# A change to a kernel

A Trainium2 kernel in Tile. Each change is traced through the code before it is run; then its result is given, and at the end why.

## The inputs

From the reference program:

~~~python
D_MODEL = 1024
BATCH = 1
SEQ = 256
DEPTH = 1
GRID_W = 64
CTX_LEN = 256
HEAD_DIM = 64
N_Q_HEADS = 8
N_KV_HEADS = 2
Q_GROUP = N_Q_HEADS // N_KV_HEADS
ATT_Q_W = N_Q_HEADS * HEAD_DIM
ATT_KV_W = N_KV_HEADS * HEAD_DIM
Q_BLOCK = 128
ROPE_THETA = 10000.0
ROPE_AXIS_DIM = HEAD_DIM // 2
HY_W = D_MODEL // 4
HY_ORDER = 2
HY_SHORT = 3
HY_BANDS = 16
HY_EMB = 2 * HY_BANDS + 1
HY_FFN = 64
HY_DECAY_TARGET = 1e-2
HY_DECAY_SHORT_PCT = 0.3
HY_DECAY_LONG_PCT = 1.5
FN_GROUPS = 4
FN_GROUP_W = D_MODEL // 16
FN_W = FN_GROUPS * FN_GROUP_W
MIX_W = ATT_Q_W + HY_W + FN_W
N_BRANCH = 3
OFF_Q = 0
OFF_K = OFF_Q + ATT_Q_W
OFF_V = OFF_K + ATT_KV_W
OFF_HY = OFF_V + ATT_KV_W
OFF_FN = OFF_HY + (HY_ORDER + 1) * HY_W
OFF_GATE = OFF_FN + FN_W
IN_W = OFF_GATE + N_BRANCH * D_MODEL
N_EXPERTS = 16
EXPERT_FF = 2 * D_MODEL
CAPACITY_FACTOR = 2
EPS = 1e-6
DEPTH_2 = 2
PLE_DIM = 256
D_MIX = D_MODEL
MLA_HEADS = 8
MLA_NOPE = 64
MLA_ROPE = 32
MLA_V = 64
Q_LORA = 256
KV_LORA = 128
def setup_inputs(seed=0):
    out = dict(first_inputs(seed))
    for name, value in second_inputs(seed + 1).items():
        if name != "x":
            out[name + "_2"] = value
    return out
def setup_inputs(seed=0):
    import zlib
    import numpy as np
    out = dict(_drawn_inputs(seed))
    spreads = {}
    factors = {'norm1_g': 5.089,
     'norm2_g': 5.782,
     'q_gain': 8.0,
     'k_gain': 8.0,
     'hy_short_b': 6.568,
     'hy_f_b1': 5.246,
     'hy_f_b2': 4.217,
     'hy_f_freq': 8.0,
     'q_norm_2': 7.341,
     'kv_norm_2': 3.752,
     'group_out_norm_2': 3.273}
    for name, (base, spread) in spreads.items():
        noise = np.random.default_rng([zlib.crc32(name.encode()), seed]).standard_normal(out[name].shape)
        drawn = base * np.exp(spread * noise) if base else spread * noise
        out[name] = jnp.asarray(drawn.astype(out[name].dtype))
    for name, factor in factors.items():
        out[name] = (out[name] * factor).astype(out[name].dtype)
    return out
~~~

## The kernel

This version passes the check below. Parts that the changes do not touch are left out, as marked.

~~~python
import math
from contextlib import ExitStack, nullcontext
import numpy as np
import concourse.bass as bass
import concourse.tile as tile
from concourse import mybir
from concourse._compat import with_exitstack
from concourse.masks import make_identity
F32 = mybir.dt.float32
F32R = mybir.dt.float32r
I32 = mybir.dt.int32
AF = mybir.ActivationFunctionType
OP = mybir.AluOpType
AX = mybir.AxisListType
PSUM = bass.MemoryType.PSUM
D = 1024
S = 256
KD = D // 128
EPS = 1e-6
NE = 16
# ... lines 21 to 28 left out
def _constants():
# ... lines 30 to 32 left out
    inv = 10000.0 ** (-np.arange(0, 32, 2, dtype=f64) / 32)
    ang = np.concatenate([(t // 64)[:, None] * inv, (t % 64)[:, None] * inv], axis=1)
# ... lines 35 to 53 left out
    frn = fr.copy()
    frn[:, 0] = nyq
    c["k_dft"] = np.concatenate([fr, fi, fi0[:, :128], frn[:, :128]], axis=1)
    gr, gi = 2.0 * fr.T / 512, 2.0 * fi0.T / 512
    gr[0] = 1.0 / 512
    gi[0] = nyq / 512
    c["k_idft"] = np.concatenate([gr, gi], axis=0)
    w = np.arange(64, dtype=f64)
    aw = 2.0 * math.pi * np.mod(np.outer(w, w), 64) / 64
    bd = np.zeros((128, 256))
    for g in range(2):
        bd[64 * g:64 * g + 64, 64 * g:64 * g + 64] = np.cos(aw)
        bd[64 * g:64 * g + 64, 128 + 64 * g:128 + 64 * g + 64] = np.sin(aw)
    c["k_bd"] = bd
    an = 2.0 * math.pi * np.mod(np.outer(t, t), 256) / 256
    c["k_cs"] = np.concatenate([np.cos(an) / 128, -np.sin(an) / 128], axis=1)
    d = t[:, None] - t[None, :]
    c["k_caus"] = np.where(d >= 0, 0.0, NEG)
    n = ((d >= 0) & (d <= 128)).astype(f64)
    n += (d >= 0) & (np.mod(d, 4) == 0) & (d <= 512)
    n += (d >= 0) & (np.mod(d, 16) == 0) & (d <= 2048)
    c["k_lnn"] = np.where(n > 0, 8.0 * np.log(np.maximum(n, 1.0)), NEG)
    inv_m = 10000.0 ** (-np.arange(0, 32, 2, dtype=f64) / 32)
    inv_d = 10000.0 ** (-np.arange(0, 64, 2, dtype=f64) / 64)
    c["k_inv"] = np.concatenate([inv_m, inv_d])[None, :]
    return {k: np.ascontiguousarray(v, dtype=np.float32) for k, v in c.items()}
def _split_2pi():
    rest, parts = 2.0 * math.pi, []
    for _ in range(3):
        e = math.floor(math.log2(rest))
        q = 2.0 ** (e - 10)
        p = math.floor(rest / q) * q
        parts.append(p)
        rest -= p
    parts.append(rest)
    return parts
class Builder:
    def __init__(self, ctx, tc, A, out, dbg=None, upto=99):
        self.ctx, self.tc, self.nc, self.A, self.out = ctx, tc, tc.nc, A, out
        self.dbg = dbg or (lambda *a: None)
        self.upto = upto
    def bcast_rows(self, ap_row, n):
        return bass.AP(tensor=ap_row.tensor, offset=ap_row.offset, ap=[[0, 128], [1, n]])
    def ring_tile(self):
        self.nload += 1
        n = self.nload % self.nring
        return self.ring[:, 2048 * n:2048 * n + 2048]
# ... lines 101 to 107 stand in the diff
                self.round = list(self.eslots)
            pool, tag, n, size = self.round.pop(0)
# ... lines 110 to 116 stand in the diff
            if opened:
                (src, key), i, opened = opened, 1, None
            else:
                opened = src, key = blocks.pop(0)
                i = 0
            self.nc.sync.dma_start(t[:, :2048], src[:, i])
            yield key, i, t[:, :2048]
    def shift(self, stack, n, side=None):
        kw = {"side": side} if side else {}
        stack.enter_context(self.tc.tile_pool(name="shift", bufs=1, **kw)).tile([128, n], F32, name="shift")
    def slot(self, i, nm, dt=F32):
        return self.M.tile([128, 2048], dt, name=nm, tag="x%d" % i)
    def mark(self, name):
        self.dbg("mark:" + name, None)
    def load(self, view, src):
        t = self.ring_tile()
        n = 1
        for x in view:
            n *= x
        v = t[:, :n]
        if len(view) == 2:
            v = v.rearrange("p (a b) -> p a b", a=view[0])
        self.nc.sync.dma_start(v, src)
        return v
    def load_cols(self, w, c0, n=256):
        return self.load([KD, n], w[:, c0:c0 + n].rearrange("(k p) n -> p k n", p=128))
    def load_rows(self, w, r0):
        return self.load([2, D], w[r0:r0 + 256, :].rearrange("(a p) n -> p a n", p=128))
    def mm3(self, out, lw, rw, start, stop, skip=False):
        mm = self.nc.tensor.matmul
        mm(out, lw[0], rw[0], start=start, stop=False, skip_group_check=skip)
        mm(out, lw[0], rw[1], start=False, stop=False, skip_group_check=skip)
        mm(out, lw[1], rw[0], start=False, stop=stop, skip_group_check=skip)
    def rstd(self, pool, ss, n, width, tag="rs"):
        nc = self.nc
        r = pool.tile([128, n], F32, name=tag, tag=tag)
        nc.scalar.activation(r, ss, AF.Sqrt, bias=self.eps, scale=1.0 / width)
        nc.vector.reciprocal(r, r)
        return r
    def sumsq(self, pool, junk, src, n_out=1, tag="ss"):
        nc = self.nc
        s = pool.tile([128, 1], F32, name=tag, tag=tag)
        nc.scalar.activation(junk, src, AF.Square, accum_out=s)
        return s
    def sin_reduced(self, pool, r, x, shape, tag):
        nc = self.nc
        k = pool.tile(shape, F32, name=tag, tag=tag)
# ... lines 164 to 171 left out
    def run(self):
        nc, tc, ctx, A = self.nc, self.tc, self.ctx, self.A
        self.nload, self.nring = -1, RING_FIRST
        self.ring = ctx.enter_context(tc.tile_pool(name="ring", bufs=1)).tile([128, 2048 * RING], F32, name="wt")
        P = self.P = ctx.enter_context(tc.tile_pool(name="persist", bufs=1))
# ... lines 177 to 182 left out
        self.pw_dram = nc.dram_tensor("ple_scratch", (2, S, D), F32).ap()
        self.x1 = P.tile([128, 2, D], F32, name="x1")
        ab = self.ab = ExitStack()
        self.M = ctx.enter_context(tc.tile_pool(name="moe_in", bufs=1, side="right"))
        self.back = self.M.tile([128, 4, 256], F32, name="back")
        self.g2b = self.M.tile([128, D], F32, name="g2b")
        with ExitStack() as st:
            self.first_mixer(st)
        self.G = ctx.enter_context(tc.tile_pool(name="gains", bufs=1))
        self.pgu = ctx.enter_context(tc.tile_pool(name="c_gu", bufs=2, space=PSUM))
        self.pac = ctx.enter_context(tc.tile_pool(name="c_acc", bufs=2, space=PSUM))
        self.ptr = ctx.enter_context(tc.tile_pool(name="c_tr", bufs=2, space=PSUM))
        if self.upto >= 2:
            with ExitStack() as st:
                self.moe(st)
        ab.close()
        if self.upto < 3:
            return
        with ExitStack() as st:
            self.second(st)
    def first_mixer(self, st):
        nc, tc, A = self.nc, self.tc, self.A
        P, M, ident = self.P, self.M, self.ident
        L = st.enter_context(tc.tile_pool(name="a_long", bufs=1))
        WS = ExitStack()
        self.shift(WS, 56)
        self.ws = [(WS.enter_context(tc.tile_pool(name="a_ws", bufs=3)), 3)]
        self.nws = -1
        SX = ExitStack()
        LX = SX.enter_context(tc.tile_pool(name="a_tok", bufs=1, side="right"))
        S2 = ExitStack()
        L2 = S2.enter_context(tc.tile_pool(name="a_mid", bufs=1))
        pp = st.enter_context(tc.tile_pool(name="a_po", bufs=1, space=PSUM))
        pt = st.enter_context(tc.tile_pool(name="a_pt", bufs=2, space=PSUM))
        pm = st.enter_context(tc.tile_pool(name="a_ps", bufs=5, space=PSUM))
        T = nc.tensor.transpose
        mm = nc.tensor.matmul
        def mps(name="mm"):
            return pm.tile([128, 512], F32, name=name, tag="mm")
# ... lines 222 to 232 left out
        at = _ROWS[1]
        nc.sync.dma_start(rows[:_ROWS[0]], A["rows"])
        E = st.enter_context(ExitStack())
        E2 = E.enter_context(tc.tile_pool(name="a_ctx", bufs=1))
        EA = E.enter_context(ExitStack())
        E1 = EA.enter_context(tc.tile_pool(name="a_early", bufs=1))
# ... lines 239 to 260 left out
        g1b = self.back.rearrange("p a b -> p (a b)")
        g2b = self.g2b
        mod_ps = {}
        def mod_step(g, k):
            if k == 0:
                mod_ps[g] = mps("mod")
            ps = mod_ps[g]
            w = self.load([2048], A["w_mod"][0, k * 128:(k + 1) * 128, g * 2048:(g + 1) * 2048])
            for j in range(4):
                last = mm(ps[32 * j:32 * j + 32, :], cst[:, k].rearrange("p a b -> p (a b)"),
                          w[:, 512 * j:512 * j + 512], start=(k == 0), stop=(k == KD - 1), skip_group_check=True)
# ... lines 272 to 274 left out
        def mod_finish(g):
            ps = mod_ps[g]
            sb = L.tile([128, 512], F32, name="modsb", tag="modsb")
            nc.vector.tensor_copy(sb, ps)
# ... lines 279 to 286 left out
            if g > 0:
                j0, gb = (0, g1b) if g == 1 else (2, g2b)
                for c in range(2):
                    pb = mps()
                    mm(pb, ident[:, 32 * (j0 + c):32 * (j0 + c) + 1].to_broadcast([128, 128]), sb, start=True, stop=True)
                    nc.vector.tensor_tensor(gb[:, 512 * c:512 * c + 512], pb, gb[:, 512 * c:512 * c + 512], op=OP.add)
        def norm_T(src, dst, scaled):
            for h in range(2):
                xn = scaled(h)
                s = self.sumsq(L, xn, src[:, h])
                r = self.rstd(L, s, 1, D)
# ... lines 298 to 304 left out
        def affine(i, src, hi, lo):
            for k in range(KD):
                sc, sh = aff[:, k, i:i + 1], modc[:, k, i:i + 1]
                nc.scalar.activation(hi[:, k], src[:, k], AF.Identity, bias=sh, scale=sc)
                nc.vector.tensor_scalar(src[:, k], src[:, k], sc, sh, op0=OP.mult, op1=OP.add)
                if k % 2:
                    ks = slice(k - 1, k + 1)
# ... lines 312 to 314 left out
        norm_T(x, xT, lambda h: E1.tile([128, D], F32, name="xn", tag="xn"))
# ... lines 316 to 335 left out
        wq_raw = [self.load_cols(w_in, 256 * i) for i in range(2)]
# ... lines 337 to 343 left out
        cx = E2.tile([128, 2, D], F32, name="cx", tag="c0")
        for h in range(2):
            nc.sync.dma_start(cx[:, h], csrc[:, h])
        nc.sync.dma_start(g1b, self.bcast_rows(A["b_mod"][0, 2048:3072], D))
        nc.sync.dma_start(g2b, self.bcast_rows(A["b_mod"][0, 5120:6144], D))
# ... lines 349 to 351 left out
        for i in range(2):
            p = mps()
            mm(p[:64, :256], wl, rhs, start=True, stop=True)
# ... lines 355 to 362 left out
        for h in range(2):
            for d in range(2):
                p = mps()
                mm(p, hf[:, 1, 128 * h:128 * h + 128], w3[:, 512 * d:512 * d + 512], start=True, stop=True)
# ... lines 367 to 373 left out
        for i, (dst, tab, c0, pmi) in enumerate(((spA[:, 0], dft, 0, 0), (spA[:, 1], dft, 128, 0), (spB[:, 0], dftn, 0, 1),
                                                 (spB[:, 1], dft, 384, 1), (spD, dftn, 128, 0))):
            p = mps()
            with tc.issue_after(mod_last.ins) if i > 1 else nullcontext():
                for h in range(2):
                    mm(p, tab[:, h, c0:c0 + 128], fpm[:, h, pmi], start=(h == 0), stop=(h == 1))
# ... lines 380 to 385 left out
        for j in range(4):
            mm(p[:, j:j + 1], hsum[:, 128 * j:128 * j + 128], self.ones[:, :1], start=True, stop=True)
        hinv = L2.tile([128, 4], F32, name="hinv")
        nc.vector.reciprocal(hinv, p[:, :4])
# ... lines 390 to 401 left out
        EA.close()
        def by_k(w):
            return [self.wsplit(w[:, 4 * i:4 * i + 4], (4, 256), off=32) for i in range(2)]
        def tok_major(out, src, h, pieces):
            hs = slice(128 * h, 128 * h + 128)
            for k in range(KD):
                w2 = pieces[k // 4]
# ... lines 409 to 420 left out
        HN = st.enter_context(ExitStack())
        H1 = HN.enter_context(tc.tile_pool(name="a_heads", bufs=1))
# ... lines 423 to 453 left out
        for i in range(2):
            pieces = by_k(wq_raw[i])
            for j in range(2):
                for h in range(2):
                    hs = slice(128 * h, 128 * h + 128)
                    for k in range(4 * j, 4 * j + 4):
                        self.mm3(pq[h][:, 256 * i:256 * i + 256], (xh[:, k, hs], xl[:, k, hs]),
                                 (pieces[j][0][:, k % 4], pieces[j][1][:, k % 4]), k == 0, k == KD - 1, skip=True)
        for h in range(2):
            n = head_norm(pq[h].rearrange("p (g d) -> p g d", g=8), 8)
            o = rope(n, 8, h, 0)
            hs = slice(128 * h, 128 * h + 128)
# ... lines 466 to 475 left out
        cn = E2.tile([128, 2, D], F32, name="cn", tag="c1")
# ... lines 477 to 481 left out
        pieces = by_k(self.load_cols(w_in, 512))
        for src, isx in (((xh, xl), True), ((ch, cl), False)):
            for h in range(2):
                p = mps()
                tok_major(p[:, :256], src, h, pieces)
# ... lines 487 to 498 left out
                bs = slice(128 * b, 128 * b + 128)
# ... lines 500 to 502 left out
        HN.close()
        E.close()
        self.dbg("vv", vv)
        self.mark("hyc")
        LB = st.enter_context(ExitStack())
        B = LB.enter_context(tc.tile_pool(name="a_late", bufs=1))
        BX = SX.enter_context(tc.tile_pool(name="a_branch", bufs=1, side="right"))
# ... lines 510 to 513 left out
        for i in range(3):
            hyu = B.tile([128, 2, 258], F32, name="hyu", tag="hyu", bufs=1)
            nc.gpsimd.memset(hyu, 0.0)
            feat_major(self.load_cols(w_in, 768 + 256 * i),
# ... lines 518 to 525 left out
        feat_major(self.load_cols(w_in, 1536), lambda p: nc.scalar.activation(fu, p, AF.Copy))
        bh = BX.tile([128, KD, 256], F32R, name="bh")
        bl = BX.tile([128, KD, 256], F32R, name="bl")
        def split_to(k0, k1, src, cols_=slice(None)):
# ... lines 530 to 532 left out
        def gate(c, br):
            g_ = BX.tile([128, 2, 256], F32, name="gate", tag="gate", bufs=4)
            feat_major(self.load_cols(w_in, 1792 + 1024 * br + 256 * c),
# ... lines 536 to 539 left out
        def att_scores(n):
            h, i = divmod(n, 4)
            at_e[n] = []
            for g in range(2):
                p = mps()
                q = qs[:, 4 * g + i, 128 * h:128 * h + 128]
                mm(p, q, kh[:, g], start=True, stop=False)
                mm(p, q, kl[:, g], start=False, stop=True)
# ... lines 548 to 552 left out
                nc.scalar.activation(e, p, AF.Exp, bias=m, scale=0.125, accum_out=s)
                nc.vector.reciprocal(s, s)
                nc.vector.tensor_scalar(e, e, s, None, op0=OP.mult)
                at_e[n].append(e)
        def att_values(n):
# ... lines 558 to 567 left out
            for b in range(4):
                for g in range(2):
                    mm(po[64 * g:64 * g + 64, 128 * i:128 * i + 128], vv[:, b, g], PT[:, n % 2, b, g],
                       start=(b == 0), stop=(b == 3), skip_group_check=True)
            if i == 3:
                split_to(0, 4, po.rearrange("p (i n) -> p i n", i=4), slice(128 * h, 128 * h + 128))
        z = u[:, 0:2]
        hz = {}
        def hy_forward(o):
# ... lines 577 to 583 left out
            for f in range(2):
                p = mps()
                for ri in range(2):
                    for h in range(2):
                        c0 = 256 * ri + 128 * f
                        mm(p[:, 256 * ri:256 * ri + 256], dft[:, h, c0:c0 + 128], zt[:, h], start=(h == 0), stop=(h == 1))
# ... lines 590 to 598 left out
        def hy_inverse(o):
            zs = hz[o]
            p = mps()
            for c in range(2):
                for f in range(4):
                    mm(p[:, 256 * c:256 * c + 256], zs[:, f, 128 * c:128 * c + 128], idft[:, f], start=(f == 0), stop=(f == 3))
# ... lines 605 to 611 left out
        def fourier():
            fv = B.tile([128, 2, 2, 256], F32, name="fv", tag="t4k")
            for c in range(2):
                p = mps()
                for h in range(2):
                    mm(p[:, 256 * h:256 * h + 256], fu[:, c, 128 * h:128 * h + 128], bd, start=True, stop=True)
                nc.scalar.activation(fv[:, :, c], p.rearrange("p (h n) -> p h n", h=2), AF.Copy)
            p = mps()
            for c in range(2):
                for i in range(4):
                    h, ri = i // 2, i % 2
                    mm(p[:, 256 * c:256 * c + 256], fv[:, h, c, 128 * ri:128 * ri + 128], cs[:, h, ri], start=(i == 0), stop=(i == 3))
            split_to(6, 8, p.rearrange("p (c n) -> p c n", c=2))
        gates0 = []
        def fill_gate():
            gates0.append(gate(0, len(gates0)))
# ... lines 628 to 641 left out
        LB.close()
        S2.close()
        WS.close()
        B = st.enter_context(tc.tile_pool(name="a_router", bufs=1))
        RS = ExitStack()
        RT = RS.enter_context(tc.tile_pool(name="a_route", bufs=1))
        WS = ExitStack()
        self.ws = [(WS.enter_context(tc.tile_pool(name="a_ws2", bufs=3)), 3)]
        wb = A["w_branch"][0]
        mT = [self.slot(a, "mT%d" % a, F32R).rearrange("p (k n) -> p k n", k=KD) for a in range(2)]
        for c in range(4):
            self.mark("branch%d" % c)
            gts = gates0
            if c:
                gts = []
                for br in range(3):
                    gts.append(gate(c, br))
# ... lines 659 to 661 left out
            for g in range(2):
                src = bass.AP(tensor=wb.tensor, offset=wb.offset + g * 256 * D + 256 * c, ap=[[D, 64], [64 * D, 4], [1, 256]])
# ... lines 664 to 681 left out
        SX.close()
# ... lines 683 to 685 left out
        WX = ExitStack()
        self.ws.append((WX.enter_context(tc.tile_pool(name="a_ws3", bufs=3, side="right")), 3))
# ... lines 688 to 693 left out
        for k in range(KD):
            mm(p[:, :16], modc[:, 24 + k, 0:1].to_broadcast([128, 128]), wr[:, k], start=(k == 0), stop=(k == KD - 1))
        lgc = B.tile([128, 16], F32, name="lgc")
        nc.vector.tensor_copy(lgc, p[:, :16])
        both = B.tile([128, 2, 8], F32, name="both")
# ... lines 699 to 701 left out
        for i in range(2):
            for b in range(2):
                mm(p[64 * b:64 * b + 64, 8 * i:8 * i + 8], ident.rearrange("p (q i) -> p i q", i=2)[:, i], both[:, :, b::2],
                   start=True, stop=True, skip_group_check=True)
# ... lines 706 to 711 left out
        acc = [[mps("wo") for c in range(2)] for h in range(2)]
        def out_mms(k, h):
            hs = slice(128 * h, 128 * h + 128)
            for c in range(2):
                cs_ = slice(512 * c, 512 * c + 512)
                self.mm3(acc[h][c], (mT[0][:, k, hs], mT[1][:, k, hs]), (wo[k][0][:, cs_], wo[k][1][:, cs_]), k == 0, k == KD - 1)
        def router(h):
            hs = slice(128 * h, 128 * h + 128)
            xt = RT.tile([128, KD, 128], F32, name="xt", tag="xt", bufs=2)
            for c in range(2):
                sl = slice(512 * c, 512 * c + 512)
                t = RT.tile([128, 512], F32, name="yt", tag="yt", bufs=2)
                nc.vector.tensor_tensor(t, acc[h][c], g1b[:, sl], op=OP.mult)
# ... lines 725 to 731 left out
            junk = RT.tile([128, D], F32, name="sqj", tag="xt", bufs=2)
            nc.scalar.activation(junk, x[:, h], AF.Square, accum_out=s)
            r = rr[h] = B.tile([128, 1], F32, name="rr", tag="rr", bufs=2)
            nc.scalar.activation(r, s, AF.Sqrt, bias=self.eps, scale=1.0 / D)
            nc.vector.reciprocal(r, r)
            p = tps()
            for k in range(KD):
                mm(p[:16, :128], wra[:, k], xt[:, k], start=(k == 0), stop=(k == KD - 1))
# ... lines 740 to 748 left out
            nc.scalar.activation(affw[:, h], lg, AF.Exp, bias=m, scale=1.0, accum_out=s)
            nc.vector.reciprocal(s, s)
# ... lines 751 to 767 left out
        WX.close()
        WS.close()
        RS.close()
        first = list(self.eslots)
        self.open_wide("ring_last", WIDE_LAST, 2)
        self.ga = ExitStack()
        once = self.ga.enter_context(tc.tile_pool(name="ring_once", bufs=1, side="right"))
        self.round = first + [(once, "wp", 1, 2)] + self.eslots[len(first):]
        GA = self.ga.enter_context(tc.tile_pool(name="gather", bufs=1, side="right"))
# ... lines 777 to 805 left out
        for es in (slice(0, 4), slice(4, 16)):
# ... lines 807 to 815 left out
    def gather(self, e0, e1, ps):
        nc = self.nc
        mm = nc.tensor.matmul
        n = 32 * (e1 - e0)
        for k in range(KD):
            p = ps()[:, :n]
            a, i = divmod(k, 2)
            ks = slice(256 * a + i, 256 * a + 256, 2)
            for h in range(2):
                mm(p, self.x1[:, h, ks], self.ohr[:, h, e0:e1].rearrange("p e s -> p (e s)"), start=(h == 0), stop=(h == 1))
            dst, sc, sh = self.xg[k][:, 32 * e0:32 * e1], self.gaff[:, 0, k:k + 1], self.gaff[:, 1, k:k + 1]
            if k % 2:
                nc.scalar.activation(dst, p, AF.Identity, bias=sh, scale=sc)
            else:
                nc.vector.tensor_scalar(dst, p, sc, sh, op0=OP.mult, op1=OP.add)
    def moe(self, st):
        nc, tc, A = self.nc, self.tc, self.A
        P, M, ident = self.P, self.M, self.ident
        T = nc.tensor.transpose
        mm = nc.tensor.matmul
        xg, back = self.xg, self.back
        acc_ = [self.accps() for h in range(2)]
        acc = [[acc_[h][:, 512 * c:512 * c + 512] for c in range(2)] for h in range(2)]
        def gate_up(e):
            pga = self.gups()
            pup = self.gups()
            blocks = [(A[nm][0, e, 256 * a:256 * a + 256, :].rearrange("(p i) n -> p i n", i=2), (g, a))
                      for a in range(4) for g, nm in enumerate(("w_gate", "w_up"))]
            done = [0, 0]
            for (g, a), i, w in self.stream(blocks):
                done[g] += 1
                with self.tc.high_priority() if e == 0 and sum(done) <= 8 else nullcontext():
                    for j in range(4):
                        mm((pga, pup)[g][32 * j:32 * j + 32, :], xg[2 * a + i][:, 32 * e:32 * e + 32], w[:, 512 * j:512 * j + 512],
                           start=(done[g] == 1), stop=(done[g] == KD), skip_group_check=True)
            return pga, pup
        gu = gate_up(0)
        self.gather(4, NE, self.trps)
        W2 = ExitStack()
        ohw = W2.enter_context(tc.tile_pool(name="b_back", bufs=1)).tile([128, 2, 16, 32], F32, name="ohw")
        for h in range(2):
            nc.vector.tensor_tensor(ohw[:, h], self.oh[:, h], self.gw[:, h, :, None].to_broadcast([128, 16, 32]), op=OP.mult)
        for g in range(4):
            p = self.trps()
            for h in range(2):
                T(p[:, 128 * h:128 * h + 128], ohw[:, h, 4 * g:4 * g + 4].rearrange("p e s -> p (e s)"), ident)
            nc.scalar.activation(back[:, g], p[:, :256], AF.Copy)
        W2.close()
        self.ga.close()
        W = st.enter_context(tc.tile_pool(name="b_work", bufs=2))
        tables = self.second_tables(W)
        y4 = None
        for e in range(NE):
            g, r = divmod(e, 4)
            pga, pup = gu if e == 0 else gate_up(e)
            a = W.tile([128, 512], F32, name="a")
            silu = nc.scalar.activation(a, pga, AF.Silu)
            if e == NE - 1:
                warm = self.G.tile([128, 1], F32, name="warm")
                with tc.issue_after(silu.ins):
                    nc.scalar.activation(warm, self.eps, AF.Sqrt)
            mul = nc.vector.tensor_tensor(a, a, pup, op=OP.mult)
            if e == 2:
                with tc.issue_after(silu.ins), tc.issue_after(mul.ins):
                    tables()
            p = self.trps()
            av = a.rearrange("p (q b) -> p b q", b=4)
            for b in range(4):
                T(p[:, 128 * b:128 * b + 128], av[:, b], ident)
            aT = W.tile([128, 4, 128], F32, name="aT")
            nc.vector.tensor_copy(aT, p.rearrange("p (b n) -> p b n", b=4))
# ... lines 887 to 916 stand in the diff
                nc.vector.tensor_tensor(x2, x2, acc[h][c], op=OP.add)
                junk = W.tile([128, 512], F32, name="a")
                nc.scalar.activation(junk, x2, AF.Square, scale=D ** -0.5, accum_out=ms[:, 0, c:c + 1])
                nc.vector.tensor_tensor(hv[:, sl], x2, self.fg[:, sl], op=OP.mult)
                nc.scalar.activation(hv[:, sl], hv[:, sl], AF.Square, scale=D ** -0.5, accum_out=ms[:, 1, c:c + 1])
                nc.vector.tensor_tensor(xn[:, sl], x2, self.fgg[:, sl], op=OP.mult)
# ... lines 923 to 930 stand in the diff
            nc.vector.scalar_tensor_tensor(self.h[:, h], self.h[:, h], m[:, 3:4], self.fg, op0=OP.mult, op1=OP.mult)
        self.dbg("h0", self.h)
    def second_tables(self, W):
        nc, A, C = self.nc, self.A, self.G
        pi = W.tile([128, 2], I32, name="pi", bufs=1)
        nc.gpsimd.dma_start(pi, A["positions_2"][0].rearrange("(h p) -> p h", p=128))
        iv = W.tile([128, 48], F32, name="iv", bufs=1)
        nc.gpsimd.dma_start(iv, self.bcast_rows(A["k_inv"][0], 48))
        grow = W.tile([128, 128], F32, name="grow", bufs=1)
        nc.vector.memset(grow, 0.0)
        nc.gpsimd.dma_start(grow[:16], A["group_out_norm_2"].rearrange("l (r p) -> (l r) p", p=128))
        rows = W.tile([2, D], F32, name="grows", bufs=1)
        for i, row in enumerate((A["final_g"], A["norm_gains_2"][0, 0])):
            nc.gpsimd.dma_start(rows[i:i + 1], row.rearrange("(a n) -> a n", a=1))
        def rest():
            pf = W.tile([128, 2], F32, name="pf", bufs=1)
            nc.vector.tensor_copy(pf, pi)
            ang = W.tile([128, 2, 48], F32, name="ang", bufs=1)
            for h in range(2):
                nc.vector.tensor_scalar(ang[:, h], iv, pf[:, h:h + 1], None, op0=OP.mult)
            red = W.tile([128, 96], F32, name="cred", bufs=1)
            self.sin_reduced(W, red, ang.rearrange("p h n -> p (h n)"), [128, 96], "credk")
            hp = W.tile([128, 1], F32, name="hp", bufs=1)
            nc.vector.memset(hp, math.pi / 2)
            sn = W.tile([128, 2, 48], F32, name="sn", bufs=1)
            cn = W.tile([128, 2, 48], F32, name="cn", bufs=1)
            nc.scalar.activation(sn.rearrange("p h n -> p (h n)"), red, AF.Sin)
            nc.scalar.activation(red, red, AF.Abs)
            nc.scalar.activation(cn.rearrange("p h n -> p (h n)"), red, AF.Sin, bias=hp, scale=-1.0)
            self.rc, self.rs = {}, {}
            for nm, o, n in (("m", 0, 16), ("d", 16, 32)):
                tcs = C.tile([128, 2, 2, n], F32, name="rc" + nm)
                tsn = C.tile([128, 2, 2, n], F32, name="rs" + nm)
                for b in range(2):
                    nc.vector.tensor_copy(tcs[:, :, b], cn[:, :, o:o + n])
                    nc.vector.tensor_scalar(tsn[:, :, b], sn[:, :, o:o + n], -1.0 if b == 0 else 1.0, None, op0=OP.mult)
                self.rc[nm], self.rs[nm] = tcs, tsn
            p = self.trps()
            nc.tensor.transpose(p[:, :128], grow, self.ident)
            self.gcol = C.tile([128, 16], F32, name="gcol")
            nc.vector.tensor_copy(self.gcol, p[:, :16])
            self.eps2 = C.tile([128, 1], F32, name="eps2")
            nc.vector.memset(self.eps2, EPS * EPS)
            self.eps4 = C.tile([128, 1], F32, name="eps4")
            nc.vector.memset(self.eps4, 4.0 * EPS)
            self.fg, self.g0 = [C.tile([128, D], F32, name="gain", tag="gain", bufs=2) for _ in range(2)]
# ... lines 977 to 981 left out
            self.fgg = W.tile([128, D], F32, name="fgg", bufs=1)
            nc.vector.tensor_tensor(self.fgg, self.fg, self.g0, op=OP.mult)
        return rest
    def gain(self, row):
        t = self.G.tile([128, D], F32, name="gain", tag="gain", bufs=2)
        self.nc.gpsimd.dma_start(t, self.bcast_rows(row, D))
        return t
    def second(self, st):
        nc, tc, A = self.nc, self.tc, self.A
        self.nload, self.nring = -1, RING
        C = self.C = st.enter_context(tc.tile_pool(name="c_long", bufs=1))
        self.shift(st, 16, "right")
        self.ws = [(st.enter_context(tc.tile_pool(name="c_ws", bufs=4, side="right")), 4)]
        self.nws = -1
        self.ws.append((st.enter_context(tc.tile_pool(name="c_ws2", bufs=2, side="right")), 2))
# ... lines 997 to 999 left out
        for nm, src in (("m", "k_caus"), ("d", "k_lnn")):
# ... lines 1001 to 1013 left out
    def open_ws(self):
        self.more_ws = ExitStack()
        self.ws.append((self.more_ws.enter_context(self.tc.tile_pool(name="c_ws3", bufs=2, side="right")), 2))
    def close_ws(self):
        self.ws.pop()
        self.more_ws.close()
    def trps(self):
        return self.ptr.tile([128, 512], F32, name="tr", tag="tr")
    def accps(self):
        return self.pac.tile([128, D], F32, name="acc", tag="acc")
    def gups(self):
        return self.pgu.tile([128, 512], F32, name="gu", tag="gu")
    def wide(self):
        self.nwide += 1
        pool, tag = self.wides[self.nwide % len(self.wides)]
        return pool.tile([128, D], F32, name="nt", tag=tag, bufs=3 if tag == "nt" else 1)
    def wsplit(self, src, shape, n=D, off=0):
# ... lines 1031 to 1033 left out
        for pool, c in self.ws:
            if i < c:
                break
            i -= c
        hi = pool.tile([128, D + 64], F32R, name="wh", tag="wh")[:, off:off + n]
        lo = pool.tile([128, D + 64], F32R, name="wl", tag="wl")[:, off:off + n]
# ... lines 1040 to 1043 left out
        nc.vector.tensor_tensor(lo, src, hi.bitcast(F32), op=OP.subtract)
        return hi, lo
    def by_k(self, w):
        return [self.wsplit(w[:, 4 * i:4 * i + 4], (4, 256)) for i in range(2)]
    def tok_major(self, out, h, pieces):
        hs = slice(128 * h, 128 * h + 128)
        for k in range(KD):
            w2 = pieces[k // 4]
            self.mm3(out, (self.hh[:, k, hs], self.hl[:, k, hs]), (w2[0][:, k % 4], w2[1][:, k % 4]), k == 0, k == KD - 1, skip=True)
    def norm_rstd(self, src, junk, width, half=False):
        nc = self.nc
        s = self.G.tile([128, 1], F32, name="ns", tag="ns", bufs=4)
        nc.scalar.activation(junk, src, AF.Square, accum_out=s)
        r = self.G.tile([128, 1], F32, name="nr", tag="nr", bufs=4)
        if half:
            nc.scalar.activation(r, s, AF.Sqrt, bias=self.eps4, scale=4.0 / width)
        else:
            nc.scalar.activation(r, s, AF.Sqrt, bias=self.eps, scale=1.0 / width)
        nc.vector.reciprocal(r, r)
        return r
    def pre_norm_half(self, h, g):
        nc = self.nc
        r = self.norm_rstd(self.h[:, h], self.wide(), D)
# ... lines 1067 to 1069 left out
    def to_operand(self, h, xn, r):
        nc = self.nc
        for q in range(2):
            sl = slice(512 * q, 512 * q + 512)
# ... lines 1074 to 1078 left out
            dst = (slice(None), slice(4 * q, 4 * q + 4), slice(128 * h, 128 * h + 128))
            nc.scalar.activation(self.hh[dst], pv, AF.Copy)
            nc.vector.tensor_tensor(self.hl[dst], pv, self.hh[dst].bitcast(F32), op=OP.subtract)
    def between(self, l, n, half, nxt, gate=None, g=None):
# ... lines 1083 to 1085 left out
        def step(h, src):
# ... lines 1087 to 1090 left out
            r = self.norm_rstd(src, self.wide() if junk is None else junk, D, half)
# ... lines 1092 to 1099 left out
    def rows_linear(self, w, nk, lhs, step, tail=None):
        acc, ws = {}, {}
# ... lines 1102 to 1104 left out
            ws[k] = self.wsplit(ws["raw"][:, k % 2], None, off=32)
        def mms(k, h, cols=(0, 1)):
            if h not in acc:
                acc[h] = [self.gups(), self.gups()] if h and tail else self.accps()
            hs = slice(128 * h, 128 * h + 128)
            for c in cols:
                cs = slice(512 * c, 512 * c + 512)
                self.mm3(acc[h][c] if h and tail else acc[h][:, cs], (lhs[0][:, k, hs], lhs[1][:, k, hs]), (ws[k][0][:, cs], ws[k][1][:, cs]),
                         k == 0, k == nk - 1)
        self.nws = 7 - (nk - 8) % 8
        for k in range(nk):
            tile_k(k)
            mms(k, 0)
            if k < nk - 8:
                mms(k, 1)
        step(0, acc[0])
        self.mark("rows1")
        for cols in ((0,), (1,)) if tail else ((0, 1),):
            for k in range(nk - 8, nk):
                mms(k, 1, cols)
        if tail:
            tail(0, acc[1][0])
            tail(1, acc[1][1])
        else:
            step(1, acc[1])
    def ffn(self, l, i):
        nc, A = self.nc, self.A
        hh, hl = self.hh, self.hl
        self.mark("ffn")
        wgt, wup = A["ffn_gate_2"][l, i], A["ffn_up_2"][l, i]
        with ExitStack() as FS:
            self.shift(FS, 48)
            F = FS.enter_context(self.tc.tile_pool(name="c_act", bufs=1))
            NF = DFF // 128
            ah = F.tile([128, NF, 256], F32R, name="ah")
            al = F.tile([128, NF, 256], F32R, name="al")
            def act(p):
                self.nfs += 1
                s = self.M.tile([128, 256], F32, name="fs", tag=("back", "g2b")[self.nfs % 2])
                nc.scalar.activation(s, p[:, 0:256], AF.Silu)
                nc.vector.tensor_tensor(s, s, p[:, 256:512], op=OP.mult)
                return s
            def put(dst, src):
                nc.scalar.activation(ah[dst], src, AF.Copy)
                nc.vector.tensor_tensor(al[dst], src, ah[dst].bitcast(F32), op=OP.subtract)
            self.nws = -1
            pieces = []
# ... lines 1152 to 1158 stand in the diff
                    s = act(p)
                    p2 = self.trps()
                    for b in range(2):
# ... lines 1162 to 1167 stand in the diff
                wu = self.load_cols(wup, 256 * c)
                for b in range(2):
                    p = self.gups()
                    for gi, w in ((0, wg), (1, wu)):
                        w2 = self.wsplit(w[:, :, 128 * b:128 * b + 128], (KD, 128), off=32)
                        for k in range(KD):
                            self.mm3(p[:, 256 * gi:256 * gi + 256], (w2[0][:, k], w2[1][:, k]), (hh[:, k], hl[:, k]),
                                     k == 0, k == KD - 1, skip=True)
                    put((slice(None), 2 * c + b), act(p))
            self.mark("down")
            step = self.between(l, 4 * i + 1, True, (l, 2) if i == 0 else (l, 6))
            self.rows_linear(A["ffn_down_2"][l, i], NF, (ah, al), step)
    def embed(self, l, Q):
        nc, A = self.nc, self.A
        pp = Q.tile([128, 2, 256], F32, name="pp")
        nc.gpsimd.dma_start(pp, A["p_2"][l, 0].rearrange("(h p) d -> p h d", p=128))
        w = self.load_rows(A["w_ple_2"][l], 0)
        pT = Q.tile([128, 2, 2, 128], F32, name="pT")
        p = self.trps()
        for h in range(2):
            for k in range(2):
                nc.tensor.transpose(p[:, 256 * h + 128 * k:256 * h + 128 * k + 128], pp[:, h, 128 * k:128 * k + 128], self.ident)
        nc.scalar.activation(pT.rearrange("p h k n -> p (h k n)"), p, AF.Copy)
        t = {}
        def product(h, c):
            if c == 0:
                t[h] = self.wide()
            p = self.gups()
            for k in range(2):
                nc.tensor.matmul(p, pT[:, h, k], w[:, k, 512 * c:512 * c + 512], start=(k == 0), stop=(k == 1))
            nc.scalar.activation(t[h][:, 512 * c:512 * c + 512], p, AF.Copy)
            if c == 1:
                nc.gpsimd.dma_start(self.pw_dram[l, 128 * h:128 * h + 128, :], t[h])
        return [lambda h=h, c=c: product(h, c) for h in range(2) for c in range(2)]
    def ple(self, l):
        nc, A = self.nc, self.A
        self.mark("ple")
        def gate(h, f):
            t, pw = self.wide(), self.wide()
            nc.gpsimd.dma_start(pw, self.pw_dram[l, 128 * h:128 * h + 128, :])
            nc.scalar.activation(t, f, AF.Sigmoid)
            nc.vector.tensor_tensor(t, t, pw, op=OP.mult)
            return t, pw
        if l == 0:
            step, tail = self.between(l, 7, False, (1, 0), gate), None
        else:
            g = self.gain(A["norm_gains_2"][l, 7])
            step, tail = self.between(l, 7, False, None, gate, g), self.last_half(l, g)
        self.rows_linear(A["w_ple_gate_2"][l], KD, (self.hh, self.hl), step, tail)
    def last_half(self, l, g):
# ... lines 1218 to 1221 left out
        def tail(c, acc):
            cs = slice(512 * c, 512 * c + 512)
            sig = nc.scalar.activation(t[:, cs], acc, AF.Sigmoid)
# ... lines 1225 to 1229 left out
            with self.tc.issue_after(sig.ins):
                nc.scalar.activation(s[:, 2:3], self.eps, AF.Sqrt)
            nc.vector.tensor_tensor_reduce(fg[:, cs], t[:, cs], t[:, cs], 1.0, 0.0, OP.mult, OP.add, s[:, 1:2])
            nc.vector.tensor_tensor(s[:, 0:1], s[:, 0:1], s[:, 1:2], op=OP.add)
            nc.scalar.activation(s[:, 3:4], s[:, 0:1], AF.Sqrt, bias=self.eps, scale=1.0 / D)
            nc.vector.tensor_tensor(t[:, cs], t[:, cs], g[:, cs], op=OP.mult)
            nc.vector.reciprocal(s[:, 3:4], s[:, 3:4])
            for c in range(2):
                cs = slice(512 * c, 512 * c + 512)
# ... lines 1239 to 1253 left out
    def mixer(self, l):
        nc, A, C, ident = self.nc, self.A, self.C, self.ident
        T, mm = nc.tensor.transpose, nc.tensor.matmul
        hh, hl = self.hh, self.hl
        with ExitStack() as XS:
            self.shift(XS, 16)
            X = XS.enter_context(self.tc.tile_pool(name="c_mix", bufs=1))
# ... lines 1261 to 1264 left out
            vd = self.M.tile([128, 2, 512], F32, name="vd", tag="g2b")
            parts = [(0, 416, lambda h, a, b: z[:, h, a:b]),
# ... lines 1267 to 1269 left out
            def col_load(c, p):
                col_w[c] = self.by_k(self.load_cols(w_in, min(256 * c, NIN - 256)))
                col_p[c] = p
            def col_half(c, h):
# ... lines 1274 to 1277 left out
                for a, b, dst in parts:
# ... lines 1279 to 1301 left out
            for h in range(2):
                ss = X.tile([128, 2], F32, name="lss", tag="lss", bufs=2)
                junk = self.wide()
                for i, (a, b) in enumerate(((0, 256), (256, 384))):
                    nc.scalar.activation(junk[:, a:b], z[:, h, a:b], AF.Square, scale=(b - a) ** -0.5, accum_out=ss[:, i:i + 1])
                nc.scalar.activation(ss, ss, AF.Sqrt, bias=self.eps, scale=1.0)
                nc.vector.reciprocal(ss, ss)
# ... lines 1309 to 1314 left out
                dst = (slice(None), slice(0, 3), slice(128 * h, 128 * h + 128))
# ... lines 1316 to 1320 left out
            YS = ExitStack()
            Y = YS.enter_context(self.tc.tile_pool(name="c_mla", bufs=1, side="right"))
            qm = Y.tile([128, 8, 96], F32, name="qm")
            km = Y.tile([128, 8, 96], F32, name="km")
            vm = self.M.tile([128, 2, 8, 64], F32, name="vm", tag="back")
# ... lines 1326 to 1333 left out
            for h in range(2):
                hs = slice(128 * h, 128 * h + 128)
# ... lines 1336 to 1343 left out
                for c in range(2):
                    p = self.gups()
                    cs = slice(512 * c, 512 * c + 512)
# ... lines 1347 to 1381 left out
            def dil_heads(h):
                hs = slice(128 * h, 128 * h + 128)
# ... lines 1384 to 1398 left out
            def group_norm(h):
                hs = slice(128 * h, 128 * h + 128)
                sq = self.wide().rearrange("p (k n) -> p k n", k=8)
                p = self.trps()
                for gi in range(2):
                    ks = slice(4 * gi, 4 * gi + 4)
                    nc.scalar.activation(sq[:, ks], oT[:, ks, hs], AF.Square)
                    for t in range(4):
                        mm(p[:, 128 * gi:128 * gi + 128], self.ones, sq[:, 4 * gi + t], start=(t == 0), stop=(t == 3), skip_group_check=True)
                r = X.tile([128, 512], F32, name="or", tag="au", bufs=3)[:, :256]
                nc.scalar.activation(r, p[:, :256], AF.Sqrt, bias=self.eps, scale=1.0 / 512)
                nc.vector.reciprocal(r, r)
                for gi in range(2):
# ... lines 1412 to 1414 left out
                    dst = (slice(None), slice(4 * gi, 4 * gi + 4), hs)
# ... lines 1416 to 1428 left out
            YS.close()
            self.open_ws()
            self.mark("dil1")
            with self.tc.tile_pool(name="c_embed", bufs=1, side="right") as Q:
# ... lines 1433 to 1440 left out
    def attend(self, X, PTs, h, po, q, k, v, mask, scale, oT):
        nc, ident = self.nc, self.ident
        T, mm = nc.tensor.transpose, nc.tensor.matmul
        e = 128 * (h + 1)
        per = 512 // e
        nb = h + 1
        def group(n0):
# ... lines 1448 to 1450 left out
            for i in range(per):
                mm(p[:, e * i:e * i + e], q(n0 + i, h), k(n0 + i, e), start=True, stop=True, skip_group_check=True)
            for i in range(per):
                nc.vector.tensor_tensor_reduce(u[:, i], p[:, e * i:e * i + e], mask[:, h, :e], -scale, 3e38, OP.add, OP.min,
                                               st[:, 0, i:i + 1])
            for i in range(per):
                nc.scalar.activation(u[:, i], u[:, i], AF.Exp, bias=st[:, 0, i:i + 1], scale=-1.0, accum_out=st[:, 1, i:i + 1])
            nc.vector.reciprocal(st[:, 2, :per], st[:, 1, :per])
# ... lines 1459 to 1467 left out
            for i in range(per):
                n = n0 + i
                for b in range(nb):
                    mm(po[64 * (n % 2):64 * (n % 2) + 64, 128 * (n // 2):128 * (n // 2) + 128], v(n, b),
                       PT[:, 128 * (nb * i + b):128 * (nb * i + b) + 128], start=(b == 0), stop=(b == nb - 1), skip_group_check=True)
# ... lines 1473 to 1481 left out
    at, r0 = {}, 0
    for nm, n in (("c", 8), ("cctx", 8), ("bmod", 48), ("n1", 8), ("n2", 8), ("sw", 18), ("sb", 6), ("hb", 4)):
        at[nm] = r0
# ... lines 1485 to 1496 left out
def kernel(**inputs):
# ... lines 1498 to 1504 left out
    for name, a in given.items():
        arrays[f"in_{name}_dram"] = a
        A[name] = nc.dram_tensor(f"in_{name}_dram", a.shape, mybir.dt.from_np(a.dtype), kind="ExternalInput").ap()
    out = nc.dram_tensor("out_0_dram", (1, S, D), F32, kind="ExternalOutput").ap()
# ... lines 1509 to 1512 left out
~~~

## The check

Each version is built for the chip and then run in the instruction-level simulator with its race detector on. The run must end, and the outputs must be finite and agree with the reference within bounds. A version can fail by a data race, a semaphore race, a deadlock, NaN or inf, wrong values, a read of memory that it has not written, or a refusal by the build. The simulator fills memory that was never written with NaN and refuses most reads of bytes that still belong to an earlier tile. Tile gives a tile its slot at its first write; tiles of one tag take their slots in the order in which the code first writes them, while other ready work may be reordered; a deadlock over slots is found when the kernel is built. The race detector takes semaphore waits and drains, with what follows from them, as order. Queue order serves between TensorE's matmuls and transposes, except in the row-tile case below; on another engine it does not order a compute instruction's write after an earlier compute instruction's read, whatever the distance. It also counts as data races, when nothing orders them, two engines on one PSUM bank and 32-partition quadrant, reads included; two matmuls from different row tiles of one tiling mode into one bank and quadrant; and two Pool instructions in which different Q7 cores both read or both write the same 16 partitions, the cores being counted from each operand's start partition. A wait on an engine's compute instruction covers its earlier compute instructions. Most reads of SBUF or PSUM bytes last written under another tensor's name are refused, padding included.

## Change 1, to the kernel above

~~~diff
--- before.py
+++ after.py
@@ -101,7 +101,7 @@
     def open_wide(self, name, wide, narrow):
         pool = self.ab.enter_context(self.tc.tile_pool(name=name, bufs=1, side="right"))
         self.eslots += [(pool, "wp", wide, 2)] * wide + [(pool, "wt", narrow, 1)] * narrow
-    def stream(self, blocks):
+    def stream(self, blocks, parts=None):
         blocks, opened = list(blocks), None
         while blocks or opened:
             if not self.round:
@@ -110,7 +110,11 @@
             t = pool.tile([128, 2048 * size], F32, name=tag, tag=tag, bufs=n) if pool else self.ring[:, tag:tag + 2048 * size]
             if size == 2 and blocks:
                 src, key = blocks.pop(0)
-                self.nc.sync.dma_start(t, src.rearrange("p i n -> p (i n)"))
+                if parts and key in parts:
+                    for q in range(4):
+                        self.nc.sync.dma_start(t[:, 1024 * q:1024 * q + 1024], src[:, q // 2, 1024 * (q % 2):1024 * (q % 2) + 1024])
+                else:
+                    self.nc.sync.dma_start(t, src.rearrange("p i n -> p (i n)"))
                 for i in range(2):
                     yield key, i, t[:, 2048 * i:2048 * i + 2048]
                 continue
@@ -887,30 +891,52 @@
             pd = self.trps()
             blocks = [(A["w_down"][0, e, 512 * j:512 * j + 512, :].rearrange("(p i b) n -> p i (b n)", i=2, b=2), j) for j in range(4)]
             t = 0
-            for j, i, w in self.stream(blocks):
+            for j, i, w in self.stream(blocks, (3,) if e == NE - 1 else None):
                 for b in range(2):
                     for c in range(4):
                         mm(pd[32 * c:32 * c + 32, :256], aT[:, 2 * i + b, 32 * j:32 * j + 32],
                            w[:, 1024 * b + 256 * c:1024 * b + 256 * c + 256], start=(t == 0), stop=(t == 15), skip_group_check=True)
                     t += 1
+            if e == NE - 1:
+                break
             if r == 0:
                 y4 = W.tile([128, D], F32, name="y4", tag="y4%d" % (g % 2), bufs=1)
             for c in range(4):
                 nc.vector.tensor_tensor(y4[32 * r:32 * r + 32, 256 * c:256 * c + 256], pd[32 * c:32 * c + 32, :256],
                                         self.g2b[32 * c:32 * c + 32, 256 * c:256 * c + 256], op=OP.mult)
-            if r == 3:
+            if r == (3 if g < 3 else 2):
+                n = 32 * (r + 1)
                 for h in range(2):
                     for c in range(2):
-                        mm(acc[h][c], back[:, g, 128 * h:128 * h + 128], y4[:, 512 * c:512 * c + 512],
-                           start=(g == 0), stop=(g == 3), skip_group_check=True)
+                        mm(acc[h][c], back[:n, g, 128 * h:128 * h + 128], y4[:n, 512 * c:512 * c + 512],
+                           start=(g == 0), stop=False, skip_group_check=True)
+            if e == NE - 4:
+                late = W.tile([128, D], F32, name="y4", tag="y40", bufs=1)
+                backc, g2c, yc = [late[:, 256 * i:256 * i + 256] for i in (0, 1)], late[:, 512:768], late[:, 768:]
+                nc.vector.memset(late[:, :512], 0.0)
+                for c in range(4):
+                    ps = slice(32 * c, 32 * c + 32)
+                    nc.vector.tensor_copy(backc[c % 2][ps], back[96:128, 3])
+                    nc.vector.tensor_copy(g2c[ps], self.g2b[ps, 256 * c:256 * c + 256])
+        nc.vector.tensor_tensor(yc, pd[:, :256], g2c, op=OP.mult)
+        for h in range(2):
+            for b in range(2):
+                for c in range(2):
+                    ps = slice(64 * c, 64 * c + 64)
+                    mm(acc[h][c][:, 256 * b:256 * b + 256], backc[b][ps, 128 * h:128 * h + 128], yc[ps],
+                       start=False, stop=True, skip_group_check=True)
         self.hh = self.slot(0, "hh", F32R).rearrange("p (k n) -> p k n", k=KD)
         self.hl = self.slot(1, "hl", F32R).rearrange("p (k n) -> p k n", k=KD)
         self.h = self.x1
         self.wides = [(W, "y40"), (self.M, "g2b")]
         self.nwide = -1
+        self.first = None
         for h in range(2):
             hv, xn = self.wide(), self.wide()
             ms = W.tile([128, 2, 2], F32, name="ms", bufs=2)
+            order = ExitStack()
+            if self.first:
+                order.enter_context(tc.issue_after(self.first[0].ins))
             for c in range(2):
                 sl = slice(512 * c, 512 * c + 512)
                 x2 = self.x1[:, h, sl]
@@ -923,8 +949,10 @@
             m = W.tile([128, 4], F32, name="mm", bufs=2)
             nc.vector.tensor_tensor(m[:, 0:2], ms[:, :, 0], ms[:, :, 1], op=OP.add)
             nc.vector.scalar_tensor_tensor(m[:, 2:3], m[:, 0:1], EPS, m[:, 1:2], op0=OP.mult, op1=OP.add)
-            nc.scalar.activation(m[:, 2:3], m[:, 2:3], AF.Sqrt, bias=self.eps2, scale=1.0)
-            nc.vector.reciprocal(m[:, 2:3], m[:, 2:3])
+            root = nc.scalar.activation(m[:, 2:3], m[:, 2:3], AF.Sqrt, bias=self.eps2, scale=1.0)
+            inv = nc.vector.reciprocal(m[:, 2:3], m[:, 2:3])
+            order.close()
+            self.first = self.first or (root, inv)
             self.to_operand(h, xn, m[:, 2:3])
             nc.scalar.activation(m[:, 3:4], m[:, 0:1], AF.Sqrt, bias=self.eps, scale=1.0)
             nc.vector.reciprocal(m[:, 3:4], m[:, 3:4])
@@ -1152,7 +1180,10 @@
             for h in range(2):
                 for c in range(2):
                     if h == 0:
-                        pieces.append([self.by_k(self.load_cols(w, 256 * c)) for w in (wgt, wup)])
+                        with ExitStack() as order:
+                            for i_ in self.first or ():
+                                order.enter_context(self.tc.issue_after(i_.ins))
+                            pieces.append([self.by_k(self.load_cols(w, 256 * c)) for w in (wgt, wup)])
                     p = self.gups()
                     for gi in range(2):
                         self.tok_major(p[:, 256 * gi:256 * gi + 256], h, pieces[c][gi])
@@ -1162,6 +1193,7 @@
                         nc.tensor.transpose(p2[:, 128 * b:128 * b + 128], s[:, 128 * b:128 * b + 128], self.ident)
                     put((slice(None), slice(2 * c, 2 * c + 2), slice(128 * h, 128 * h + 128)),
                         p2[:, :256].rearrange("p (b n) -> p b n", b=2))
+            self.first = None
             self.mark("ffnm")
             for c in range(2, NF // 2):
                 wg = self.load_cols(wgt, 256 * c)
~~~

### Trace

1. The hunks in order.
- `stream` gains `parts`. A wide block whose key is in `parts` is loaded by four DMAs of 1024 columns into `t`.
- `moe` passes `(3,)` for e = 15 and breaks before the `y4` step. Group 3 is combined at r = 2 over 96 partitions, with `stop=False` everywhere. A new tile `late` with tag `y40` holds `backc`, `g2c` and `yc`. After the loop, one multiply writes `yc` and eight matmuls write `acc[h][c]` in PSUM.
- `self.first` and `issue_after` edges are added in the norm loop.
- `ffn` places its first weight loads and splits behind `root` and `inv`, then clears `self.first`.

2. Split DMA. `src` for `w_down` is `p i (b n)`, shape [128, 2, 2048]. q = 0..3 reads `src[:, 0, 0:1024]`, `[:, 0, 1024:2048]`, `[:, 1, 0:1024]` and `[:, 1, 1024:2048]` into `t` columns 0, 1024, 2048 and 3072. The old `p (i n)` layout puts i at 2048·i, so the bytes land in the same places. All 4096 columns are written, in disjoint ranges. `parts` is passed only from the `w_down` call, where keys are the integers j. The narrow branch is unchanged.

3. Group combine. For g = 0, 1, 2 the test is r == 3, n = 128, as before. For g = 3 it fires at e = 14 with n = 96. `y4` (tag `y41`) has rows 0..95 written at e = 12, 13, 14, and the matmul reads `y4[:96]` and `back[:96, 3]`. Rows 96..127 are never read. `start=(g == 0)` clears each bank once and those matmuls write all 512 columns on all four quadrants, so later matmuls accumulate.

4. Slot of `late`. Does tag `y40` with `bufs=1` deadlock? Tiles of that tag in order are `y4` for g = 0, `y4` for g = 2, `late` at e = 12, then `hv` through `wide()`. The g = 2 tile is last read by the matmuls at e = 11, before the memset of `late`. `late` is last read by the eight final matmuls. `hv` for h = 0 (`nwide` = 0, tag `y40`) is first written in the norm loop after those matmuls in program order, and nothing in them depends on `hv`. The shape is [128, D] in each case, so SBUF use does not grow.

5. Contents of `late`. `backc[0]` is columns 0..255, `backc[1]` 256..511, `g2c` 512..767, `yc` 768..1023. The memset zeroes columns 0..511. The copies run as follows:
- c = 0: `backc[0][0:32]`
- c = 1: `backc[1][32:64]`
- c = 2: `backc[0][64:96]`
- c = 3: `backc[1][96:128]`

Each takes `back[96:128, 3]`, the rows of expert 15, written before the loop by `nc.scalar.activation(back[:, g], p[:, :256], AF.Copy)`. `g2c[ps]` is written for all four quadrants from `g2b[ps, 256c:256c+256]`. Each copy has one input of 32 partitions starting on a quadrant boundary. `yc` is written whole by `tensor_tensor(yc, pd[:, :256], g2c)`, one PSUM input and one SBUF input, both from partition 0. `pd` of e = 15 has all four quadrants written. Every read has a writer under the name of `late`.

6. Values of the final matmuls. Quadrant k of `yc` holds output columns 256k..256k+255 of expert 15, scaled by the gate. For b = 0, c = 0, `ps` = 0:64: `backc[0]` is live on 0:32 and zero on 32:64, which picks quadrant 0 for `acc[h][0][:, 0:256]`, global columns 0..255. b = 0, c = 1 picks quadrant 2 for global 512..767. b = 1, c = 0 picks quadrant 1 for 256..511, and b = 1, c = 1 picks quadrant 3 for 768..1023. The arithmetic matches the removed path.

7. Row tiles and banks of the final matmuls. Operands with `ps` = 0:64 sit in the row tile at 0, and those with 64:128 in the row tile at 64. The Trainium skill, "TensorE: Matmul & The Clock Gate", ties the row position to the operands' start partition. `accps` is [128, 1024] fp32, 4 KiB, two banks, and `acc[h][c]` is the 512-column half c, one bank each. Call them A0, A1 for h = 0 and B0, B1 for h = 1. The sequence is:
- h = 0: (A0, row 0), (A1, row 64), (A0, row 0), (A1, row 64)
- h = 1: (B0, row 0), (B1, row 64), (B0, row 0), (B1, row 64)

Do two row tiles of the 64-row mode meet in one bank? The Trainium skill, "PSUM — Partial Sum Buffer", warns that writes from different row tiles of one tiling mode into one bank and quadrant collide. Here c selects both `ps` and the bank, so A0 and B0 see only row 0, and A1 and B1 only row 64.

8. Against the earlier writers of those banks. The e = 14 matmuls with K = 96 start at partition 0 and need more than 64 rows, so they are not of the 64-row mode. The rule names row tiles of one mode, so queue order covers them against the row-64 matmuls. In addition the final matmuls wait on the VectorE write of `yc`, which waits on the last `pd` matmul of e = 15, issued after the e = 14 combine in program order. The 96-partition operands start at 0 and have equal partition counts, M = 128 and N = 512.

9. Group flags. `stop=True` now comes twice per bank, on disjoint column halves, with `skip_group_check=True`. After (b = 0) stops on columns 0..255, (b = 1) adds onto columns 256..511 with `start=False`. The PSUM page states that `last_mm` leaves the bits set, so the add lands on the partial sum. The VectorE add `tensor_tensor(x2, x2, acc[h][c])` reads a whole bank and so depends on both halves.

10. `issue_after` in the norm loop. At h = 0 `self.first` is None, and `(root, inv)` is stored. At h = 1 the ScalarE instructions in the block get an edge behind `root` of h = 0. Could `root` depend on them? It reads `m` built from `ms` of h = 0 only. The h = 1 tiles `hv` and `xn` wait for the h = 0 slots, whose readers precede them in the code. All edges point backward in program order.

11. `issue_after` in `ffn`. On the first call the ScalarE and VectorE instructions of `wsplit` go behind `root` and `inv`. Those two need no `ws` slot and no ring tile, so no cycle forms. Lines 1040 to 1043 of `wsplit` are left out. `self.first = None` makes later calls iterate over `()`, and `moe` sets the attribute before `second` runs.

12. PSUM slots of tag `tr`. The break leaves `pd` of e = 15 live until the `yc` multiply, which precedes `to_operand`. With `bufs=2` no added tile competes for the slot.

13. Weighing. No fault follows from the printed lines. The riskiest new access is the final matmul from row tile 64 into `acc[h][1]`, closed by `ps = slice(64 * c, 64 * c + 64)` sharing its index with the bank `acc[h][c]`. Next is the reuse of tag `y40`, closed by the e = 11 matmuls coming before the memset. The version is expected to pass, with a build refusal or a reported bank race as the remaining risk.

Verdict before the run: it passes the check (chance of passing: 80 in 100).

### Result

The version passed the check.

## Why change 1 passed

A near version failed with a data race:

~~~text
PsumBankConflict: PSUM bank conflict (core 0): PE WRITE(acc_3073) and the earlier PE WRITE(acc_3073) both use PSUM bank 2, partitions 0-31, and nothing orders them: the earlier instruction is PE instruction #3873 and engine PE is only synchronized with PE instructions through #3872. PSUM collision: two Tensor Engine matmuls from different row tiles (stationary operands at SBUF partitions 0 and 32, tiling mode 32x128) write the same PSUM bank quadrant (partitions 0-127 and 0-127) without ordering. The PE array runs different row tiles of one tiling mode concurrently; on trn2 this is NRT error 1004 (PSUM_COLLISION) at 4 or more fp32 columns per matmul and silently wrong sums at 1-2 columns.
[cut]
~~~

From that version to this one:

~~~diff
--- before.py
+++ after.py
@@ -913,22 +913,17 @@
             if e == NE - 4:
                 late = W.tile([128, D], F32, name="y4", tag="y40", bufs=1)
-                backc, g2c, yc = [late[:, 256 * i:256 * i + 256] for i in range(3)]
+                backc, g2c, yc = [late[:, 256 * i:256 * i + 256] for i in (0, 1)], late[:, 512:768], late[:, 768:]
+                nc.vector.memset(late[:, :512], 0.0)
                 for c in range(4):
                     ps = slice(32 * c, 32 * c + 32)
-                    nc.vector.tensor_copy(backc[ps], back[96:128, 3])
+                    nc.vector.tensor_copy(backc[c % 2][ps], back[96:128, 3])
                     nc.vector.tensor_copy(g2c[ps], self.g2b[ps, 256 * c:256 * c + 256])
         nc.vector.tensor_tensor(yc, pd[:, :256], g2c, op=OP.mult)
-        past = {}
-        for turn in range(2):
-            for h in range(2):
-                for cc in range(2):
-                    c = 2 * cc + (turn + h) % 2
-                    ps = slice(32 * c, 32 * c + 32)
-                    t = mm(acc[h][cc][:, 256 * (c % 2):256 * (c % 2) + 256], backc[ps, 128 * h:128 * h + 128], yc[ps],
-                           start=False, stop=True, skip_group_check=True)
-                    for p in past.values() if turn else ():
-                        tc.add_manual_dep(t.ins, p.ins.name, mybir.DependencyInfo(mybir.DependencyClass.Sync, mybir.DependencyReason.DATA), reason="bank")
-                    if not turn:
-                        past[h, cc] = t
+        for h in range(2):
+            for b in range(2):
+                for c in range(2):
+                    ps = slice(64 * c, 64 * c + 64)
+                    mm(acc[h][c][:, 256 * b:256 * b + 256], backc[b][ps, 128 * h:128 * h + 128], yc[ps],
+                       start=False, stop=True, skip_group_check=True)
         self.hh = self.slot(0, "hh", F32R).rearrange("p (k n) -> p k n", k=KD)
         self.hl = self.slot(1, "hl", F32R).rearrange("p (k n) -> p k n", k=KD)
~~~

The weakest place is the set of eight final matmuls into `acc[h][c]`. The deciding rule stands both in the message and in the Trainium skill, "PSUM — Partial Sum Buffer": two matmuls from different row tiles of one tiling mode collide when they write one bank and quadrant unordered.

The near version used `c = 2 * cc + (turn + h) % 2` with 32-row operands. Bank `acc[0][0]` was written from row tile 0 at turn 0 and from row tile 32 at turn 1, and `acc[1][0]` in the reverse order. Ordering rested on `add_manual_dep` alone, and the detector found none for one pair. The message reports partitions 0 and 32, mode 32x128, bank 2. The message names no source line, but the pair is one of those two, since `acc[0][1]` and `acc[1][1]` took only row tiles 64 and 96.

The passing version uses `ps = slice(64 * c, 64 * c + 64)` with output `acc[h][c]`. One index picks both the row tile and the bank, so each bank sees a single row tile of the 64-row mode. The memset of `late[:, :512]` zeroes the other quadrant in `backc[b]`, so the wider contraction adds only zeros. No chip run of either version is shown.

The trace in hindsight. Step 7 decided it: c selects both `ps` and the bank, which is the line that separates this version from the failing one. One line of step 1 is false: `ffn` does not put its weight loads behind `root` and `inv`, because `issue_after` adds edges only on the engine of its instruction and `load_cols` issues its DMA from `nc.sync`; only the splits are held, as step 11 says. The verdict did not rest on that line. The pass settles, for the simulator only, that the 96-row combine at e = 14 raises no conflict with the row-64 matmuls (step 8), that tag `y40` builds without deadlock (step 4), and that two `stop=True` per bank are accepted (step 9). Step 11 rested on left-out lines of `wsplit` for its ScalarE instruction. Step 8 inferred the tiling mode of a 96-row operand without a printed source.

To carry over. When a change adds matmuls whose operands start at different SBUF partitions, list bank, quadrant and row tile for each one and check that no PSUM bank and quadrant is written from two row tiles of one tiling mode without a real wait or an explicit drain. Tying the partition slice and the bank to the same index removes the pair.
